# A change to a kernel

A Trainium2 kernel in Tile. Each change is traced through the code before it is run; then its result is given, and at the end why.

## The inputs

From the reference program:

~~~python
D_MODEL = 2048
BATCH = 1
SEQ = 256
DEPTH = 1
SB_HEADS = 8
SB_HEAD_DIM = 128
SB_WIDTH = SB_HEADS * SB_HEAD_DIM
Q_BLOCK = 128
S5_WIDTH = 1024
S5_GROUP = 16
S5_GROUPS = S5_WIDTH // S5_GROUP
S5_STATE = 64
ML_HEADS = 4
ML_HEAD_DIM = 256
ML_WIDTH = ML_HEADS * ML_HEAD_DIM
ML_CHUNK = 64
ML_CONV = 4
N_GROUPS = 4
EXPERTS_PER_GROUP = 8
N_EXPERTS = N_GROUPS * EXPERTS_PER_GROUP
TOP_K = 2
EXPERT_FF = 256
EPS = 1e-6
IN_SIZES = (SB_WIDTH, SB_WIDTH, SB_WIDTH,
            S5_WIDTH,
            ML_WIDTH, ML_WIDTH, ML_WIDTH, ML_WIDTH,
            ML_HEADS, ML_HEADS,
            D_MODEL, D_MODEL, D_MODEL)
IN_COLS = sum(IN_SIZES)
kernel_name = "hybrid_sb_s5_mlstm_hmoe_adaln"
~~~

The reference program's inputs, by name, type and shape:

~~~text
x: float32 [1, 256, 2048]
c: float32 [1, 2048]
norm_mix_g: float32 [1, 2048]
norm_moe_g: float32 [1, 2048]
final_g: float32 [2048]
w_ada: float32 [1, 2048, 12288]
b_ada: float32 [1, 12288]
w_in: float32 [1, 2048, 14344]
ml_conv: float32 [1, 4, 2048]
ml_i_bias: float32 [1, 4]
ml_f_bias: float32 [1, 4]
s5_lam_re: float32 [1, 64, 64]
s5_lam_im: float32 [1, 64, 64]
s5_log_dt: float32 [1, 64]
s5_b_re: float32 [1, 64, 64, 16]
s5_b_im: float32 [1, 64, 64, 16]
s5_c_re: float32 [1, 64, 16, 64]
s5_c_im: float32 [1, 64, 16, 64]
s5_d: float32 [1, 1024]
s5_w_glu: float32 [1, 1024, 1024]
p_sb: float32 [1, 1024, 2048]
p_s5: float32 [1, 1024, 2048]
p_ml: float32 [1, 1024, 2048]
w_out: float32 [1, 2048, 2048]
moe_w_group: float32 [1, 2048, 4]
moe_b_group: float32 [1, 4]
moe_w_router: float32 [1, 2048, 32]
moe_b_router: float32 [1, 32]
moe_w1: float32 [1, 32, 2048, 256]
moe_w3: float32 [1, 32, 2048, 256]
moe_w2: float32 [1, 32, 256, 2048]
~~~

## The kernel

This version passes the check below. Parts that the changes do not touch are left out, as marked.

~~~python
import math
from contextlib import ExitStack
import numpy as np
import concourse.bass as bass
import concourse.tile as tile
from concourse import mybir
from concourse._compat import with_exitstack
F32 = mybir.dt.float32
F32R = mybir.dt.float32r
I32 = mybir.dt.int32
AF = mybir.ActivationFunctionType
ALU = mybir.AluOpType
AX = mybir.AxisListType
PSUM = bass.MemoryType.PSUM
P = 128
D = 2048
T = 256
W = 1024
NE = 32
FF = 256
# ... lines 21 to 36 left out
def kernel_body(ctx: ExitStack, tc: tile.TileContext, A, out, dbg=None):
# ... lines 38 to 43 left out
    ps = pool("ps", bufs=4, space=PSUM)
    def psum(tag, name):
        return ps.tile([P, 512], F32, tag=tag, name=name)
# ... lines 47 to 73 left out
    hT = [cp.tile([P, 16, T], F32R, tag=f"H{i}", name=f"hT{i}") for i in range(2)]
    def load_raw(src_ap, shape, name, rp=None, bufs=None):
        raw = (rp or st).tile([P, 2048], F32, tag="raw", bufs=bufs, name=name)
# ... lines 77 to 86 left out
    def split(src, shape, name):
        hi = st.tile([P, 1024], F32R, tag="hi", name=name + "h")
        lo = st.tile([P, 1024], F32R, tag="lo", name=name + "l")
        names = "abc"[:len(shape)]
        kw = {names[i]: shape[i] for i in range(len(shape))}
        hv, lv = hi, lo
        if len(shape) > 1:
            pat = f"p ({' '.join(names)}) -> p {' '.join(names)}"
            hv, lv = hi.rearrange(pat, **kw), lo.rearrange(pat, **kw)
        nc.scalar.copy(out=hv, in_=src)
        nc.vector.tensor_tensor(out=lv, in0=src, in1=hv.bitcast(F32), op=ALU.subtract)
        return hv, lv
    def wsplit(src_ap, name):
        raw = load_raw(src_ap, (4, 512), name)
        parts = [split(raw[:, 2 * h:2 * h + 2, :], (2, 512), f"{name}_{h}") for h in range(2)]
        return lambda kk: (parts[kk // 2][0][:, kk % 2], parts[kk // 2][1][:, kk % 2])
    def mm3(o, lhs, rhs, start, stop, **kw):
        nc.tensor.matmul(o, lhsT=lhs[0], rhs=rhs[0], start=start, stop=False, **kw)
        nc.tensor.matmul(o, lhsT=lhs[0], rhs=rhs[1], start=False, stop=False, **kw)
        nc.tensor.matmul(o, lhsT=lhs[1], rhs=rhs[0], start=False, stop=stop, **kw)
# ... lines 107 to 110 left out
    class ChanChunk:
        def __init__(self, name, src, nk, mov, tag, evac):
            self.name, self.src, self.nj, self.mov, self.tag, self.evac = name, src, nk // 4, mov, tag, evac
        def step(self, j):
# ... lines 115 to 118 left out
            for kk in range(4):
                wh, wl = w(kk)
# ... lines 121 to 133 left out
    class TokChunk:
        def __init__(self, name, src, nk, mov, tag, evac):
            self.name, self.src, self.nj, self.mov, self.tag, self.evac = name, src, nk // 4, mov, tag, evac
        def run(self):
            b = [psum(self.tag, f"{self.name}_b{i}") for i in range(2)]
            for j in range(self.nj):
                w = wsplit(self.src(j), f"{self.name}_w{j}")
                for kk in range(4):
                    wh, wl = w(kk)
# ... lines 143 to 154 left out
    def transpose(o, i, n):
        nc.tensor.transpose(o, i, ident[:n, :n])
    def scoped(name, **kw):
        es = ExitStack()
        return es, es.enter_context(tc.tile_pool(name=name, bufs=1, reuse_waits="tile", **kw))
# ... lines 160 to 163 left out
    modc = cp.tile([P, 6, 16], F32, name="modc")
    G1 = cp.tile([P, 16], F32, name="G1")
    def ada_cols(v, acc, ncols, kcols):
        pt = psum("ms", f"adac{v}_{kcols}")
        n = ncols // 128
        for q in range(n):
            blk, kk = divmod(q, 4)
# ... lines 171 to 174 left out
    def ada_first(v, j):
        acc = pbp.tile([P, 1024], F32, tag="acc", bufs=1, name=f"acc{v}_{j}")
        a = acc[:, :512]
        for jr in range(4):
            raw = load_raw(A["w_ada"][512 * jr:512 * jr + 512, v * D + 512 * j:v * D + 512 * j + 512]
# ... lines 180 to 187 left out
    def ada_rest():
        for v in (2, 3, 4, 5):
            for half in range(2):
                acc = pbp.tile([P, 1024], F32, tag="acc", bufs=1, name=f"accr{v}_{half}")
                for jr in range(4):
                    for kp in range(2):
                        c0 = v * D + 1024 * half
                        raw = load_raw(A["w_ada"][512 * jr:512 * jr + 512, c0:c0 + 1024]
# ... lines 196 to 211 left out
        for tt in range(2):
            junk = st.tile([P, D], F32, tag="raw", name=f"junk{tt}")
            nc.scalar.activation(junk, x_sb[:, tt, :], AF.Square, accum_out=ss[:, tt:tt + 1])
        nc.scalar.activation(rstd, ss, AF.Sqrt, bias=eps_t, scale=1.0 / D)
        nc.vector.reciprocal(rstd, rstd)
        for tt in range(2):
            nc.vector.tensor_scalar(x_sb[:, tt, :], x_sb[:, tt, :], rstd[:, tt:tt + 1], None, op0=ALU.mult)
    def hT_block(j):
        sl = slice(4 * j, 4 * j + 4)
# ... lines 221 to 223 left out
        for kp in range(2):
            pt = psum("ms", f"xT{j}_{kp}").rearrange("p (k t) -> p k t", k=2)
            for q in range(2):
                kk = 2 * kp + q
# ... lines 228 to 230 left out
            for q in range(2):
                kk = 2 * kp + q
                k = 4 * j + kk
                nc.scalar.activation(h[:, kk, :], pt[:, q, :], AF.Identity, bias=modc[:, 0, k:k + 1],
                                     scale=G1[:, k:k + 1])
        nc.scalar.copy(out=hT[0][:, sl, :], in_=h)
# ... lines 237 to 239 left out
    def s5_params():
# ... lines 241 to 254 left out
        V = nc.vector
        xr, xi = t32(), t32()
        V.tensor_tensor(out=v2(xr), in0=v2(lre), in1=dtb, op=ALU.mult)
        V.tensor_tensor(out=v2(xi), in0=v2(lim), in1=dtb, op=ALU.mult)
# ... lines 259 to 276 left out
        V.tensor_tensor(out=cm1, in0=sh, in1=sh, op=ALU.mult)
# ... lines 278 to 284 left out
        V.tensor_tensor(out=em, in0=em, in1=xc, op=ALU.mult)
        V.tensor_tensor(out=mk, in0=xc, in1=xr, op=ALU.is_equal)
        V.tensor_scalar(em2, er, 1.0, None, op0=ALU.subtract)
        V.tensor_tensor(out=em, in0=em, in1=em2, op=ALU.subtract)
        V.tensor_tensor(out=em, in0=em, in1=mk, op=ALU.mult)
        V.tensor_tensor(out=em, in0=em, in1=em2, op=ALU.add)
        nr, ni, lr = t32(), t32(), t32()
        V.tensor_tensor(out=nr, in0=em, in1=cm1, op=ALU.mult)
        V.tensor_tensor(out=nr, in0=nr, in1=em, op=ALU.add)
        V.tensor_tensor(out=nr, in0=nr, in1=cm1, op=ALU.add)
        V.tensor_tensor(out=ni, in0=er, in1=sn, op=ALU.mult)
        V.tensor_scalar(lr, cm1, 1.0, None, op0=ALU.add)
        V.tensor_tensor(out=lr, in0=lr, in1=er, op=ALU.mult)
        dn, t1, cr, ci = t32(), t32(), t32(), t32()
        V.tensor_tensor(out=dn, in0=lre, in1=lre, op=ALU.mult)
        V.tensor_tensor(out=t1, in0=lim, in1=lim, op=ALU.mult)
        V.tensor_tensor(out=dn, in0=dn, in1=t1, op=ALU.add)
        V.reciprocal(dn, dn)
        V.tensor_tensor(out=cr, in0=nr, in1=lre, op=ALU.mult)
        V.tensor_tensor(out=t1, in0=ni, in1=lim, op=ALU.mult)
        V.tensor_tensor(out=cr, in0=cr, in1=t1, op=ALU.add)
        V.tensor_tensor(out=cr, in0=cr, in1=dn, op=ALU.mult)
        V.tensor_tensor(out=ci, in0=ni, in1=lre, op=ALU.mult)
        V.tensor_tensor(out=t1, in0=nr, in1=lim, op=ALU.mult)
        V.tensor_tensor(out=ci, in0=ci, in1=t1, op=ALU.subtract)
        V.tensor_tensor(out=ci, in0=ci, in1=dn, op=ALU.mult)
        pt = psum("ms", "s5c")
# ... lines 312 to 319 left out
        V.tensor_copy(out=LI, in_=pt[:, 32:64])
        V.tensor_scalar(LIn, pt[:, 32:64], -1.0, None, op0=ALU.mult)
        V.tensor_copy(out=cf, in_=pt[:, 64:128].rearrange("p (r j) -> p r j", r=2))
# ... lines 323 to 367 left out
        pt = psum("ms", "stgT")
        transpose(pt[:, :72], stg, 72)
        tapd = cp.tile([P, 72], F32, name="tapd")
        V.tensor_copy(out=tapd, in_=pt[:, :72])
        s5["tap"] = tapd[:, :64].rearrange("p (w c) -> p w c", w=4)
        s5["d"] = tapd[:, 64:72]
    def ev_copy(dst, c0, scale=None):
        def f(i, b):
            o = dst[:, c0 + 2 * i:c0 + 2 * i + 2, :]
            if scale is None:
                nc.scalar.copy(out=o, in_=b)
            else:
                nc.scalar.activation(o, b, AF.Copy, scale=scale)
        return f
    def ev_conv(dst, c0, q0):
        def f(i, b):
            for m in range(2):
# ... lines 385 to 389 left out
                for s in range(1, 4):
                    nc.vector.scalar_tensor_tensor(o[:, s:], b[:, m, :T - s], tap[:, 3 - s, col:col + 1],
                                                   o[:, s:], op0=ALU.mult, op1=ALU.add)
            o2 = dst[:, 2 * i:2 * i + 2, :]
            nc.scalar.activation(o2, o2, AF.Silu)
        return f
    def ev_tok(dst):
        def f(tt, b):
            nc.scalar.copy(out=dst[:, tt, :], in_=b)
        return f
    TB = 128
    def s5_run():
# ... lines 402 to 405 left out
        V = nc.vector
        for tb in range(T // TB):
# ... lines 408 to 410 left out
            for r in range(2):
                for u4 in range(2):
                    bank = [psum("ms", f"bub{tb}_{r}_{u4}_{q}").rearrange("p (u t) -> p u t", u=4)
                            for q in range(4)]
                    for uu in range(4):
                        ut = 4 * u4 + uu
                        for q in range(4):
                            sl = slice(32 * q, 32 * q + 32)
                            nc.tensor.matmul(bank[q][:, uu, :], lhsT=BT[sl, ut, r, :],
                                             rhs=u_sb[sl, ut, t0:t0 + TB], start=True, stop=True)
                    for q in range(4):
                        nc.scalar.copy(out=buv[:, r, 4 * u4:4 * u4 + 4, q, :], in_=bank[q])
                    yield
            for t in range(TB):
                cur = bu[:, :, :, t]
# ... lines 426 to 434 left out
                V.tensor_tensor(out=pp, in0=pp, in1=qq, op=ALU.add)
                V.tensor_tensor(out=cur, in0=cur, in1=pp, op=ALU.add)
# ... lines 437 to 440 left out
            for u4 in range(2):
                pt = psum("ms", f"yc{tb}_{u4}").rearrange("p (u t) -> p u t", u=4)
                for uu in range(4):
                    ut = 4 * u4 + uu
                    for q in range(4):
                        sl = slice(32 * q, 32 * q + 32)
# ... lines 447 to 449 left out
                for uu in range(4):
                    ut = 4 * u4 + uu
                    o = u_sb[:, ut, t0:t0 + TB]
                    V.scalar_tensor_tensor(o, o, s5["d"][:, ut:ut + 1], pt[:, uu, :], op0=ALU.mult, op1=ALU.add)
# ... lines 454 to 457 left out
        nc.scalar.copy(out=ygs[0], in_=yg)
        V.tensor_tensor(out=ygs[1], in0=yg, in1=ygs[0].bitcast(F32), op=ALU.subtract)
        s5["ygs"] = ygs
        yield
    def glu_chunk(c4, ysp):
        def ev(i, b):
            sg = pbp.tile([P, 2, T], F32, tag="sgb", bufs=2, name=f"glu{c4}_{i}")
# ... lines 465 to 467 left out
            nc.scalar.copy(out=ysp[0][:, c:c + 2, :], in_=sg)
            nc.vector.tensor_tensor(out=ysp[1][:, c:c + 2, :], in0=sg, in1=ysp[0][:, c:c + 2, :].bitcast(F32),
                                    op=ALU.subtract)
        ChanChunk(f"glu{c4}", rows_kp(A["s5_w_glu"], 512 * c4), 8, s5["ygs"], "mm", ev).run()
    ml = {}
    p1 = None
    def gates_chunk():
# ... lines 475 to 479 left out
        wh = p1.tile([P, 16, 8], F32R, name="wifh")
        wl = p1.tile([P, 16, 8], F32R, name="wifl")
        nc.scalar.copy(out=wh, in_=wif)
        nc.vector.tensor_tensor(out=wl, in0=wif, in1=wh.bitcast(F32), op=ALU.subtract)
# ... lines 484 to 486 left out
        pt = psum("ms", "gif")
        for k in range(16):
            mm3(pt[:8, :T], (wh[:, k, :], wl[:, k, :]), (hT[0][:, k, :], hT[1][:, k, :]), k == 0, k == 15)
        g8 = p1.tile([8, T], F32, name="g8")
        nc.scalar.activation(g8, pt[:8, :T], AF.Identity, bias=bias8)
# ... lines 492 to 494 left out
        V = nc.vector
        e4 = p1.tile([4, T], F32, name="e4")
        nc.scalar.activation(e4, f4, AF.Abs)
        nc.scalar.activation(e4, e4, AF.Exp, scale=-1.0)
        nc.scalar.activation(e4, e4, AF.Ln, bias=ones[:4, 0:1])
        V.scalar_tensor_tensor(f4, f4, 0.0, e4, op0=ALU.min, op1=ALU.subtract)
        on4 = cp.tile([4, T], F32, name="on4")
        nc.gpsimd.memset(on4, 1.0)
        V.tensor_tensor_scan(e4, on4, f4, 0.0, op0=ALU.mult, op1=ALU.add)
        F4 = e4
        a4 = i4
        V.tensor_tensor(out=a4, in0=i4, in1=F4, op=ALU.subtract)
        M4 = p1.tile([4, T], F32, name="M4")
        V.tensor_tensor_scan(M4, on4, a4, 0.0, op0=ALU.mult, op1=ALU.max)
        em4 = F4
        V.tensor_tensor(out=em4, in0=F4, in1=M4, op=ALU.add)
        nc.scalar.activation(em4, em4, AF.Exp, scale=-1.0)
        pa = psum("ms", "aT")
# ... lines 513 to 515 left out
        V.tensor_copy(out=acol, in_=pa[:, :8].rearrange("p (s h) -> p s h", s=2))
        ml["M4"], ml["em4"], ml["acol"] = M4, em4, acol
    SEG = ((0, 0, 256), (256, 128, 256))
    def mlstm_den(den_ps, h, hh, S):
        for s in range(2):
            o, t0, t1 = SEG[s]
            nc.tensor.matmul(den_ps[:4, t0:t1], lhsT=colsel[:, h, :], rhs=S[:, o:o + t1 - t0],
                             start=(hh == 0 and s == 0), stop=(hh == 1 and s == 1), skip_group_check=True)
    def mlstm_scores(qt, kt, h, hh):
        V = nc.vector
        pm = psum("ms", f"Mb{h}")
        nc.tensor.matmul(pm[:, :T], lhsT=sel4[:, h, :], rhs=ml["M4"], start=True, stop=True)
        E = p1.tile([P, 384], F32, tag="E", bufs=2, name=f"mlE{h}")
        for s in range(2):
            o, t0, t1 = SEG[s]
            V.tensor_scalar(E[:, o:o + t1 - t0], pm[:, t0:t1], ml["acol"][:, s, h:h + 1], 0.0,
                            op0=ALU.subtract, op1=ALU.max)
        nc.scalar.activation(E, E, AF.Exp, scale=-1.0)
        for o in (0, 256):
            V.tensor_tensor(out=E[:, o:o + 128], in0=E[:, o:o + 128], in1=le, op=ALU.mult)
        pk = psum("ms", f"kq{h}")
        for s in range(2):
            o, t0, t1 = SEG[s]
            for d in range(2):
                nc.tensor.matmul(pk[:, o:o + t1 - t0], lhsT=kt[:, 2 * hh + d, 128 * s:128 * s + 128],
                                 rhs=qt[:, 2 * hh + d, t0:t1], start=(d == 0), stop=(d == 1))
        S = p1.tile([P, 384], F32, tag="mlS", bufs=2, name=f"mlS{h}")
        V.scalar_tensor_tensor(S, pk[:, :384], 256.0 ** -0.5, E, op0=ALU.mult, op1=ALU.mult)
        return S
    def mlstm_out(h, hh, S, v_sb, o_sb, rec4, yd):
        V = nc.vector
        pn = psum("ms", f"num{h}").rearrange("p (v t) -> p v t", v=2)
        for vt in range(2):
            c0 = 256 * hh + 128 * vt
# ... lines 550 to 553 left out
        pr = psum("ms", f"rb{h}")
        nc.tensor.matmul(pr[:, :T], lhsT=sel4[:, h, :], rhs=rec4, start=True, stop=True)
        y = p1.tile([P, 2, T], F32, tag="mly", name=f"mly{h}")
        for vt in range(2):
            V.tensor_tensor(out=y[:, vt, :], in0=o_sb[:, 2 * hh + vt, :], in1=pr[:, :T], op=ALU.mult)
        V.tensor_tensor(out=y, in0=y, in1=pn, op=ALU.mult)
        nc.gpsimd.dma_start(out=yd[:, 2 * h:2 * h + 2, :], in_=y)
    def mlstm_rec(den_ps):
        V = nc.vector
        r4 = p1.tile([4, T], F32, tag="f4", name="r4")
        nc.scalar.activation(r4, den_ps[:4, :T], AF.Abs)
        V.tensor_tensor(out=r4, in0=r4, in1=ml["em4"], op=ALU.max)
        V.reciprocal(r4, r4)
        return r4
    def sb_head(h, hh, qt, kt, v_sb, yd):
        V = nc.vector
        pz = psum("ms", f"z{h}")
        for s in range(2):
            o, t0, t1 = SEG[s]
            nc.tensor.matmul(pz[:, o:o + t1 - t0], lhsT=kt[:, hh, 128 * s:128 * s + 128], rhs=qt[:, hh, t0:t1],
                             start=True, stop=True)
        z = pz[:, :384]
        l = p1.tile([P, 384], F32, tag="E", bufs=2, name=f"sbl{h}")
        nc.scalar.activation(l, z, AF.Abs)
        nc.scalar.activation(l, l, AF.Exp, scale=-1.0)
        nc.scalar.activation(l, l, AF.Ln, bias=ones[:, 0:1])
        sp = p1.tile([P, 384], F32, tag="sbs", bufs=2, name=f"sbs{h}")
        V.scalar_tensor_tensor(sp, z, 0.0, l, op0=ALU.max, op1=ALU.add)
        V.scalar_tensor_tensor(l, z, 0.0, l, op0=ALU.min, op1=ALU.subtract)
        for o in (0, 256):
            V.tensor_tensor(out=sp[:, o:o + 128], in0=sp[:, o:o + 128], in1=lt, op=ALU.mult)
        pr = psum("ms", f"rest{h}")
# ... lines 586 to 588 left out
        V.tensor_tensor(out=l, in0=l, in1=pr[:, :384], op=ALU.subtract)
# ... lines 590 to 592 left out
        py = psum("ms", f"sy{h}")
        for s in range(2):
            o, t0, t1 = SEG[s]
            nc.tensor.matmul(py[:, t0:t1], lhsT=v_sb[:, s, 128 * hh:128 * hh + 128], rhs=l[:, o:o + t1 - t0],
                             start=(s == 0), stop=(s == 1))
        y = p1.tile([P, T], F32, tag="sby", bufs=2, name=f"sby{h}")
        nc.scalar.copy(out=y, in_=py[:, :T])
# ... lines 600 to 607 left out
    early = [ChanChunk(f"u{i}", rows4(w_in, COL["u"] + 512 * i), 16, hT, "mm", ev_copy(u_sb, 4 * i))
# ... lines 609 to 618 left out
    for _ in s5g:
# ... lines 620 to 646 left out
    for i in range(2):
        mq, mk = qk_tile("mlq", i), qk_tile("mlk", i)
        for nm, t in (("mlq", mq), ("mlk", mk)):
            ChanChunk(f"{nm}{i}", rows4(w_in, COL[nm] + 512 * i), 16, hT, "mm",
                      ev_conv(t, 4 * i, 8 * (nm == "mlk"))).run()
        SS = [mlstm_scores(mq, mk, 2 * i + hh, hh) for hh in range(2)]
        mv = p1.tile([P, 2, 512], F32, tag=f"v{i}", name=f"mlv{i}")
        TokChunk(f"mlv{i}", rows4(w_in, COL["mlv"] + 512 * i), 16, hT, "mm", ev_tok(mv)).run()
        den = psum("ms", f"den{i}")
        for hh in range(2):
            mlstm_den(den, 2 * i + hh, hh, SS[hh])
        rec4 = mlstm_rec(den)
        mo = p1.tile([P, 4, T], F32, tag=f"o{i}", name=f"mlo{i}")
        ChanChunk(f"mlo{i}", rows4(w_in, COL["mlo"] + 512 * i), 16, hT, "mm", ev_sig(mo)).run()
        for hh in range(2):
            mlstm_out(2 * i + hh, hh, SS[hh], mv, mo, rec4, ymld)
    for i in range(2):
        sq, sk = qk_tile("sbq", i), qk_tile("sbk", i)
        for nm, t, sc in (("sbq", sq, 128.0 ** -0.5), ("sbk", sk, None)):
            ChanChunk(f"{nm}{i}", rows4(w_in, COL[nm] + 512 * i), 16, hT, "mm", ev_copy(t, 0, sc)).run()
        sv = p1.tile([P, 2, 512], F32, tag=f"v{i}", name=f"sbv{i}")
        TokChunk(f"sbv{i}", rows4(w_in, COL["sbv"] + 512 * i), 16, hT, "mm", ev_tok(sv)).run()
        for hh in range(4):
            todo.append(lambda h=4 * i + hh, hh=hh, sq=sq, sk=sk, sv=sv: sb_head(h, hh, sq, sk, sv, ysbd))
# ... lines 671 to 677 left out
    def ytiles(nm):
        return [pz["p"].tile([P, 8, T], F32R, tag=f"Y{i}", bufs=2, name=f"{nm}{i}") for i in range(2)]
    def yload(nm, yd):
        y = ytiles(nm)
        raw = load_raw(yd, (8, T), nm + "r")
        nc.scalar.copy(out=y[0], in_=raw)
        nc.vector.tensor_tensor(out=y[1], in0=raw, in1=y[0].bitcast(F32), op=ALU.subtract)
        return y
    def branch(bi, g, pmat, mk, late):
        ysp = None if late else mk()
        for c4 in range(4):
            sgs = []
            def ev_g(i, b, c4=c4, sgs=sgs):
                sg = pbp.tile([P, 2, T], F32, tag="sgb", bufs=2, name=f"sg{g}{c4}{i}")
                nc.scalar.activation(sg, b, AF.Sigmoid)
                sgs.append(sg)
            def ev_p(i, b, c4=c4, sgs=sgs):
# ... lines 695 to 699 left out
                else:
                    nc.vector.tensor_tensor(out=sg, in0=sg, in1=b, op=ALU.mult)
                    nc.vector.tensor_tensor(out=mt, in0=mt, in1=sg, op=ALU.add)
            ChanChunk(f"{g}{c4}", rows4(w_in, COL[g] + 512 * c4), 16, hT, "mm", ev_g).run()
            if ysp is None:
# ... lines 705 to 708 left out
            ChanChunk(f"p{g}{c4}", rows_kp(A[pmat], 512 * c4), 8, ysp, "mm", ev_p).run()
    branch(0, "g_ml", "p_ml", lambda: yload("yml", ymld), True)
    branch(1, "g_sb", "p_sb", lambda: yload("ysb", ysbd), False)
    for _ in s5r:
# ... lines 713 to 720 left out
    for _ in adag:
# ... lines 722 to 725 left out
    for c4 in range(4):
        sl = slice(4 * c4, 4 * c4 + 4)
        nc.scalar.copy(out=mh[0][:, sl, :], in_=mT[:, sl, :])
        nc.vector.tensor_tensor(out=mh[1][:, sl, :], in0=mT[:, sl, :], in1=mh[0][:, sl, :].bitcast(F32),
                                op=ALU.subtract)
# ... lines 731 to 733 left out
    V = nc.vector
    pd = pool("pd", bufs=1, reuse_waits="tile")
    x1 = pd.tile([P, 2, D], F32, name="x1")
    nc.sync.dma_start(out=x1, in_=A["x"].rearrange("(t p) d -> p t d", p=P))
    grow = dr.tile([2, D], F32, name="grow")
    def gate_row(i, v):
        nc.gpsimd.dma_start(out=grow[i].rearrange("(j q k) -> q j k", q=P, k=4),
                            in_=modc[:, v, :].rearrange("p (j k) -> p j k", k=4))
        dst = pd.tile([P, D], F32, tag="gb", name=f"gb{v}")
        nc.gpsimd.dma_start(out=dst, in_=grow[i].rearrange("(o c) -> o c", o=1).to_broadcast([P, D]))
        return dst
    gb1 = gate_row(0, 2)
    wr = pd.tile([P, 16, 36], F32, name="wr")
    for nm, n, o in (("moe_w_group", 4, 0), ("moe_w_router", 32, 4)):
        wt = pd.tile([P, 4, 4 * n], F32, tag="jk", bufs=2, name=f"{nm}_t")
        nc.gpsimd.dma_start(out=wt, in_=A[nm].rearrange("(j p k) c -> p j (k c)", p=P, k=4))
        nc.gpsimd.tensor_copy(out=wr[:, :, o:o + n], in_=wt.rearrange("p j (k c) -> p (j k) c", k=4))
    rb = pd.tile([1, 36], F32, name="rb")
    nc.gpsimd.dma_start(out=rb[:, 0:4], in_=A["moe_b_group"].rearrange("(o c) -> o c", o=1))
    nc.gpsimd.dma_start(out=rb[:, 4:36], in_=A["moe_b_router"].rearrange("(o c) -> o c", o=1))
    G2 = cp.tile([P, 16], F32, name="G2")
    V.scalar_tensor_tensor(G2, modc[:, 4, :], 1.0, gmoe.rearrange("p j k -> p (j k)"), op0=ALU.add, op1=ALU.mult)
    wg = pd.tile([P, 16, 36], F32, name="wg")
    V.tensor_tensor(out=wg, in0=wr, in1=G2[:, :, None].to_broadcast([P, 16, 36]), op=ALU.mult)
    ssp = cp.tile([P, 2, 4], F32, name="ssp")
    L2 = pd.tile([P, 36], F32, name="L2")
    def shift_logits():
        pt = psum("ms", "l2r")
        for k in range(16):
            nc.tensor.matmul(pt[:1, :36], lhsT=modc[:, 3, k:k + 1], rhs=wr[:, k, :], start=(k == 0), stop=(k == 15))
        row = pd.tile([1, 36], F32, name="l2row")
        V.tensor_tensor(out=row, in0=pt[:1, :36], in1=rb, op=ALU.add)
        pt = psum("ms", "l2b")
        nc.tensor.matmul(pt[:, :36], lhsT=ones[0:1, :], rhs=row, start=True, stop=True)
        V.tensor_copy(out=L2, in_=pt[:, :36])
    L1 = pd.tile([P, 2, 36], F32, name="L1")
    def ev_out(c4):
        def f(tt, b):
            sl = slice(512 * c4, 512 * c4 + 512)
            tmp = pd.tile([P, 512], F32, tag="jk", bufs=2, name=f"ot{c4}{tt}")
            V.tensor_tensor(out=tmp, in0=b, in1=gb1[:, sl], op=ALU.mult)
            V.tensor_tensor(out=x1[:, tt, sl], in0=x1[:, tt, sl], in1=tmp, op=ALU.add)
            sq = pd.tile([P, 512], F32, tag="sq", name=f"sq1_{c4}{tt}")
            nc.scalar.activation(sq, x1[:, tt, sl], AF.Square, accum_out=ssp[:, tt, c4:c4 + 1])
            pt = psum("ms", f"x1T{c4}{tt}").rearrange("p (k t) -> p k t", k=4)
            for kk in range(4):
                transpose(pt[:, kk, :], x1[:, tt, 512 * c4 + kk:512 * c4 + 512:4], P)
            xt = pd.tile([P, 4, 128], F32, tag="x1T", bufs=2, name=f"x1Ts{c4}{tt}")
            V.tensor_copy(out=xt, in_=pt)
            pt = psum("ms", f"logits{c4}{tt}")
            for kk in range(4):
                nc.tensor.matmul(pt[:, :36], lhsT=xt[:, kk, :], rhs=wg[:, 4 * c4 + kk, :], start=(kk == 0),
                                 stop=(kk == 3))
            if c4 == 0:
                V.tensor_copy(out=L1[:, tt, :], in_=pt[:, :36])
            else:
                V.tensor_tensor(out=L1[:, tt, :], in0=L1[:, tt, :], in1=pt[:, :36], op=ALU.add)
# ... lines 791 to 793 left out
    for c4 in range(4):
        TokChunk(f"wo{c4}", rows_kp(A["w_out"], 512 * c4), 16, mh, "mm", ev_out(c4)).run()
    def rstd_of(ssparts, nm):
        r = cp.tile([P, 2], F32, name=nm)
        V.tensor_reduce(out=r, in_=ssparts, axis=AX.X, op=ALU.add)
        nc.scalar.activation(r, r, AF.Sqrt, bias=eps_t, scale=1.0 / D)
# ... lines 800 to 803 left out
    def sm(shape, nm):
        return pd.tile(shape, F32, name=nm)
    lg = sm([P, 2, 36], "lg")
    for tt in range(2):
        V.scalar_tensor_tensor(lg[:, tt, :], L1[:, tt, :], r2[:, tt:tt + 1], L2, op0=ALU.mult,
                               op1=ALU.add)
    G = lg[:, :, 0:4]
    E = lg[:, :, 4:36].rearrange("p t (g e) -> p t g e", g=4)
    def first_max(src, n, iot, nm):
        mx = sm([P, 2], nm + "mx")
        V.tensor_reduce(out=mx, in_=src, axis=AX.X, op=ALU.max)
        oh = sm([P, 2, n], nm + "oh")
        mn = sm([P, 2], nm + "mn")
        V.tensor_tensor(out=oh, in0=src, in1=mx[:, :, None].to_broadcast([P, 2, n]), op=ALU.is_equal)
        V.scalar_tensor_tensor(oh, oh, -100.0, iot[:, None, :].to_broadcast([P, 2, n]), op0=ALU.mult, op1=ALU.add)
        V.tensor_reduce(out=mn, in_=oh, axis=AX.X, op=ALU.min)
        V.tensor_tensor(out=oh, in0=oh, in1=mn[:, :, None].to_broadcast([P, 2, n]), op=ALU.is_equal)
        return mx, oh
    gm, oh = first_max(G, 4, iota4, "g")
    prk = psum("ms", "rank")
    nc.tensor.matmul(prk[:, 0:4], lhsT=lt, rhs=oh[:, 0, :], start=True, stop=True)
    nc.tensor.matmul(prk[:, 4:8], lhsT=ones, rhs=oh[:, 0, :], start=True, stop=False)
    nc.tensor.matmul(prk[:, 4:8], lhsT=lt, rhs=oh[:, 1, :], start=False, stop=True)
    xs = [cp.tile([P, 2, D], F32R, tag=f"H{i}", name=f"xs{i}") for i in range(2)]
    def xs_piece(tt, c):
        sl = slice(1024 * c, 1024 * c + 1024)
        nc.scalar.activation(xs[0][:, tt, sl], x1[:, tt, sl], AF.Copy, scale=r2[:, tt:tt + 1])
        V.scalar_tensor_tensor(xs[1][:, tt, sl], x1[:, tt, sl], r2[:, tt:tt + 1], xs[0][:, tt, sl].bitcast(F32),
                               op0=ALU.mult, op1=ALU.subtract)
    xs_piece(0, 0)
    rk4 = sm([P, 2, 4], "rk4")
    V.tensor_tensor(out=rk4, in0=prk[:, :8].rearrange("p (t g) -> p t g", t=2), in1=oh, op=ALU.mult)
    rank = sm([P, 2], "rank_t")
    V.tensor_reduce(out=rank, in_=rk4, axis=AX.X, op=ALU.add)
    sel = pd.tile([P, 2, 4, 128], F32R, name="sel")
    def sel_group(g):
        for tt in range(2):
            V.tensor_scalar(sel[:, tt, g, :], iota, rank[:, tt:tt + 1], oh[:, tt, g:g + 1], op0=ALU.is_equal,
                            op1=ALU.mult)
    sel_group(0)
# ... lines 844 to 873 stand in the diff
    gw = sm([P, 2], "gw")
    V.tensor_reduce(out=gw, in_=ex, axis=AX.X, op=ALU.add)
    V.reciprocal(gw, gw)
    eg4 = sm([P, 2, 8, 4], "eg4")
    V.tensor_tensor(out=eg4, in0=E.rearrange("p t g e -> p t e g"),
                    in1=oh[:, :, None, :].to_broadcast([P, 2, 8, 4]), op=ALU.mult)
    eg = sm([P, 2, 8], "eg")
    V.tensor_reduce(out=eg, in_=eg4, axis=AX.X, op=ALU.add)
    v1, oh1 = first_max(eg, 8, iota8, "e1")
    e2 = sm([P, 2, 8], "e2")
    V.scalar_tensor_tensor(e2, oh1, -3.0e38, eg, op0=ALU.mult, op1=ALU.add)
    v2, oh2 = first_max(e2, 8, iota8, "e2_")
    dd = sm([P, 2], "dd")
    V.tensor_tensor(out=dd, in0=v2, in1=v1, op=ALU.subtract)
    nc.scalar.activation(dd, dd, AF.Exp)
    w1t = sm([P, 2], "w1t")
    V.tensor_scalar(w1t, dd, 1.0, None, op0=ALU.add)
    V.reciprocal(w1t, w1t)
    V.tensor_tensor(out=w1t, in0=w1t, in1=gw, op=ALU.mult)
    V.tensor_tensor(out=dd, in0=dd, in1=w1t, op=ALU.mult)
    V.tensor_tensor(out=oh1, in0=oh1, in1=w1t[:, :, None].to_broadcast([P, 2, 8]), op=ALU.mult)
    V.tensor_tensor(out=oh2, in0=oh2, in1=dd[:, :, None].to_broadcast([P, 2, 8]), op=ALU.mult)
    within = sm([P, 2, 8], "within")
    V.tensor_tensor(out=within, in0=oh1, in1=oh2, op=ALU.add)
    gg = pd.tile([P, 4, 8], F32, name="gg")
    def slot_gates(g):
        pg = psum("ms", f"gg{g}")
        for tt in range(2):
            nc.tensor.matmul(pg[:, :8], lhsT=sel[:, tt, g, :].bitcast(F32), rhs=within[:, tt, :],
                             start=(tt == 0), stop=(tt == 1))
        V.tensor_copy(out=gg[:, g, :], in_=pg[:, :8])
    def sel_T(g):
        pt = psum("ms", f"selT{g}")
        for tt in range(2):
            transpose(pt[:, 128 * tt:128 * tt + 128], sel[:, tt, g, :].bitcast(F32), P)
        o = pd.tile([P, T], F32R, tag="selT", bufs=2, name=f"selTs{g}")
        nc.scalar.copy(out=o, in_=pt[:, :T])
        return o
# ... lines 912 to 914 left out
    cnt_ps = psum("ms", "cnt")
    for tt in range(2):
        nc.tensor.matmul(cnt_ps[:1, 0:4], lhsT=ones[:, 0:1], rhs=oh[:, tt, :], start=(tt == 0), stop=(tt == 1))
    big = pd.tile([1, 4], F32, name="big")
    cnt2 = pd.tile([1, 2], F32, name="cnt2")
    V.tensor_reduce(out=cnt2[:, 0:1], in_=cnt_ps[:1, 0:4], axis=AX.X, op=ALU.max)
    V.tensor_scalar(big, cnt_ps[:1, 0:4], 128.5, 8.0, op0=ALU.is_ge, op1=ALU.mult)
    V.tensor_tensor(out=big, in0=big, in1=iota4[:1], op=ALU.mult)
    V.tensor_reduce(out=cnt2[:, 1:2], in_=big, axis=AX.X, op=ALU.max)
    cnti = pd.tile([1, 2], I32, name="cnti")
    V.tensor_copy(out=cnti, in_=cnt2)
    nraw = [0]
    def moe_raw(name):
        nraw[0] += 1
        rp = st if nraw[0] % 5 in (0, 2, 4) else pd
        return rp.tile([P, 2048], F32, tag="raw", bufs=3 if rp is st else 2, name=name)
    def moe_w13(e, j):
        raw = moe_raw(f"w13_{e}_{j}").rearrange("p (w k f) -> p w k f", w=2, k=4)
        for wi, nm in enumerate(("moe_w1", "moe_w3")):
            nc.sync.dma_start(out=raw[:, wi], in_=A[nm][e, 512 * j:512 * j + 512, :]
                              .rearrange("(p k) f -> p k f", k=4))
        parts = [split(raw[:, :, 2 * h:2 * h + 2, :].rearrange("p w k f -> p k w f"), (2, 2, 256),
                       f"w13_{e}_{j}_{h}") for h in range(2)]
# ... lines 938 to 988 stand in the diff
        V.tensor_tensor(out=t, in0=py[c], in1=gb2[:, sl], op=ALU.mult)
        nc.scalar.copy(out=yh[0][:, sl], in_=t)
        V.tensor_tensor(out=yh[1][:, sl], in0=t, in1=yh[0][:, sl].bitcast(F32), op=ALU.subtract)
    def combine(lhs, rhs, nm, c, after=None):
        sl = slice(512 * c, 512 * c + 512)
        for tt in range(2):
            pt = psum("ms", f"sc{nm}{tt}{c}")
            for i, r in enumerate(rhs):
                nc.tensor.matmul(pt, lhsT=lhs[:, 128 * tt:128 * tt + 128], rhs=r[:, sl],
                                 start=(i == 0), stop=(i == len(rhs) - 1))
            V.tensor_tensor(out=x1[:, tt, sl], in0=x1[:, tt, sl], in1=pt, op=ALU.add)
            if after is not None:
                after(c, tt, sl)
    def overflow():
        load = dict(min_val=0, skip_runtime_bounds_check_because="counted in the kernel")
        _, (nmax,) = nc.values_load_multi_w_load_instructions(cnti[0:1, 0:1], max_val=T, **load)
        with tc.If(nmax > 128):
            _, (e0,) = nc.values_load_multi_w_load_instructions(cnti[0:1, 1:2], engines=[mybir.EngineType.SP],
                                                                max_val=24, **load)
            rk2 = pd.tile([P, 2], F32, name="rk2")
            V.tensor_scalar(rk2, rank, 128.0, None, op0=ALU.subtract)
            so = pd.tile([P, 2, 128], F32R, tag="x1T", bufs=2, name="so")
            for tt in range(2):
                V.tensor_scalar(so[:, tt, :], iota, rk2[:, tt:tt + 1], None, op0=ALU.is_equal)
            soT = pd.tile([P, T], F32, tag="x1T", bufs=2, name="soT")
            pt = psum("ms", "soTp")
            for tt in range(2):
                transpose(pt[:, 128 * tt:128 * tt + 128], so[:, tt, :].bitcast(F32), P)
            nc.scalar.copy(out=soT, in_=pt[:, :T])
            go = pd.tile([P, 8], F32, name="go")
            pt = psum("ms", "gop")
# ... lines 1020 to 1023 left out
            xo = pd.tile([P, 16, P], F32, tag="XG0", bufs=2, name="xo")
            for k in range(16):
                c0 = 512 * (k // 4) + k % 4
                pt = psum("ms", f"xo{k}")
                for i in range(2):
                    for tt in range(2):
                        nc.tensor.matmul(pt[:, :128], lhsT=xs[i][:, tt, c0:c0 + 509:4], rhs=so[:, tt, :],
                                         start=(i == 0 and tt == 0), stop=(i == 1 and tt == 1))
                nc.scalar.activation(xo[:, k, :], pt[:, :128], AF.Identity, bias=modc[:, 3, k:k + 1],
                                     scale=G2[:, k:k + 1])
            py2 = [psum("mm", f"yo{c}") for c in range(4)]
            for el in range(8):
                ph = psum("ms", f"ho{el}")
                for j in range(4):
                    raw = st.tile([P, 2048], F32, tag="raw", name=f"o13_{el}_{j}")
                    rv = raw.rearrange("p (w k f) -> p w k f", w=2, k=4)
                    for wi, nm in enumerate(("moe_w1", "moe_w3")):
                        nc.sync.dma_start(out=rv[:, wi], in_=A[nm][bass.ds(e0 + el, 1), 512 * j:512 * j + 512, :]
                                          .rearrange("o (p k) f -> p (o k) f", k=4))
                    for kk in range(4):
                        k = 4 * j + kk
                        nc.tensor.matmul(ph, lhsT=xo[:, k, :], rhs=rv[:, :, kk, :], start=(k == 0), stop=(k == 15))
                s1 = pd.tile([P, FF], F32, tag="s1", bufs=2, name=f"so1_{el}")
                nc.scalar.activation(s1, ph[:, :FF], AF.Silu)
                V.scalar_tensor_tensor(s1, ph[:, FF:], go[:, el:el + 1], s1, op0=ALU.mult, op1=ALU.mult)
                pt = psum("ms", f"hoT{el}")
                for f in range(2):
                    transpose(pt[:, 128 * f:128 * f + 128], s1[:, 128 * f:128 * f + 128], P)
                ho = pd.tile([P, 2, P], F32, tag="hh0", bufs=2, name=f"ho_{el}")
                nc.scalar.copy(out=ho, in_=pt[:, :T].rearrange("p (f s) -> p f s", f=2))
                for f in range(2):
                    raw = st.tile([P, 2048], F32, tag="raw", name=f"o2_{el}_{f}")
                    nc.sync.dma_start(out=raw, in_=A["moe_w2"][bass.ds(e0 + el, 1), 128 * f:128 * f + 128, :]
                                      .rearrange("o p n -> p (o n)"))
                    for c in range(4):
                        nc.tensor.matmul(py2[c], lhsT=ho[:, f, :], rhs=raw[:, 512 * c:512 * c + 512],
                                         start=(el == 0 and f == 0), stop=(el == 7 and f == 1))
            yo = pd.tile([P, D], F32, tag="XG1", bufs=2, name="yo")
            for c in range(4):
                V.tensor_tensor(out=yo[:, 512 * c:512 * c + 512], in0=py2[c], in1=gb2[:, 512 * c:512 * c + 512],
# ... lines 1064 to 1089 stand in the diff
    nc.gpsimd.dma_start(out=fg, in_=A["final_g"].rearrange("(o c) -> o c", o=1).to_broadcast([P, D]))
    ss3 = cp.tile([P, 2, 4], F32, name="ss3")
# ... lines 1092 to 1098 stand in the diff
    r3 = rstd_of(ss3, "r3")
    for tt in range(2):
        for h in range(2):
            sl = slice(1024 * h, 1024 * h + 1024)
            V.scalar_tensor_tensor(x1[:, tt, sl], x1[:, tt, sl], r3[:, tt:tt + 1], fg[:, sl], op0=ALU.mult,
                                   op1=ALU.mult)
            nc.sync.dma_start(out=out[128 * tt:128 * tt + 128, sl], in_=x1[:, tt, sl])
_SHAPES = dict(
    x=(T, D), c=(D,), norm_mix_g=(D,), norm_moe_g=(D,), final_g=(D,), w_ada=(D, 6 * D), b_ada=(6 * D,),
    w_in=(D, 14344), ml_conv=(4, 2 * W), ml_i_bias=(4,), ml_f_bias=(4,), s5_lam_re=(64, 64), s5_lam_im=(64, 64),
    s5_log_dt=(64,), s5_b_re=(64, 64, 16), s5_b_im=(64, 64, 16), s5_c_re=(64, 16, 64), s5_c_im=(64, 16, 64),
    s5_d=(W,), s5_w_glu=(W, W), p_sb=(W, D), p_s5=(W, D), p_ml=(W, D), w_out=(D, D), moe_w_group=(D, 4),
    moe_b_group=(4,), moe_w_router=(D, 32), moe_b_router=(32,), moe_w1=(NE, D, FF), moe_w3=(NE, D, FF),
    moe_w2=(NE, FF, D))
def kernel(**inputs):
    import concourse.bacc as bacc
    from concourse.bass_utils import run_bass_kernel_spmd
    nc = bacc.Bacc("TRN2", target_bir_lowering=False, num_devices=1)
    arrays, args = {}, {}
    for name, shape in list(_SHAPES.items()) + [("consts", (P, CONST_COLS))]:
# ... lines 1119 to 1122 left out
    out = nc.dram_tensor("out_0_dram", (T, D), F32, kind="ExternalOutput").ap()
# ... lines 1124 to 1126 left out
    return r.results[0]["out_0_dram"].reshape(1, T, D)
~~~

## The check

Each version is built for the chip and then run in the instruction-level simulator with its race detector on. The run must end, and the outputs must be finite and agree with the reference within bounds. A version can fail by a data race, a semaphore race, a deadlock, NaN or inf, wrong values, a read of memory that it has not written, or a refusal by the build. The simulator fills memory that was never written with NaN and refuses most reads of bytes that still belong to an earlier tile. Tile gives a tile its slot at its first write; tiles of one tag take their slots in the order in which the code first writes them, while other ready work may be reordered; a deadlock over slots is found when the kernel is built.

## Change 1, to the kernel above

~~~diff
--- before.py
+++ after.py
@@ -844,30 +844,31 @@
     xs_piece(1, 0)
     xs_piece(0, 1)
     xs_piece(1, 1)
-    def gather(g):
-        XG = [pd.tile([P, 16, P], F32R, tag=f"XG{i}", bufs=2, name=f"XG{i}_{g}") for i in range(2)]
-        for j in range(4):
-            pt = psum("ms", f"xg{g}{j}").rearrange("p (k s) -> p k s", k=4)
-            for kk in range(4):
-                for i in range(2):
-                    for tt in range(2):
-                        nc.tensor.matmul(pt[:, kk, :], lhsT=xs[i][:, tt, 512 * j + kk:512 * j + 512:4],
-                                         rhs=sel[:, tt, g, :], start=(i == 0 and tt == 0),
-                                         stop=(i == 1 and tt == 1))
-            h = pd.tile([P, 4, P], F32, tag="x1T", bufs=2, name=f"hg{g}{j}")
-            for kk in range(4):
-                k = 4 * j + kk
-                if kk % 2 == 0:
-                    nc.scalar.activation(h[:, kk, :], pt[:, kk, :], AF.Identity, bias=modc[:, 3, k:k + 1],
-                                         scale=G2[:, k:k + 1])
-                else:
-                    V.tensor_scalar(h[:, kk, :], pt[:, kk, :], G2[:, k:k + 1], modc[:, 3, k:k + 1], op0=ALU.mult,
-                                    op1=ALU.add)
-            xh, xl = (XG[i][:, 4 * j:4 * j + 4, :] for i in range(2))
-            nc.scalar.copy(out=xh, in_=h)
-            V.tensor_tensor(out=xl, in0=h, in1=xh.bitcast(F32), op=ALU.subtract)
-        return XG
-    XG = gather(0)
+    def gather_tiles(g):
+        return [pd.tile([P, 16, P], F32R, tag=f"XG{i}", bufs=2, name=f"XG{i}_{g}") for i in range(2)]
+    def gather(XG, g, j):
+        pt = psum("ms", f"xg{g}{j}").rearrange("p (k s) -> p k s", k=4)
+        for kk in range(4):
+            for i in range(2):
+                for tt in range(2):
+                    nc.tensor.matmul(pt[:, kk, :], lhsT=xs[i][:, tt, 512 * j + kk:512 * j + 512:4],
+                                     rhs=sel[:, tt, g, :], start=(i == 0 and tt == 0),
+                                     stop=(i == 1 and tt == 1))
+        h = pd.tile([P, 4, P], F32, tag="x1T", bufs=2, name=f"hg{g}{j}")
+        for kk in range(4):
+            k = 4 * j + kk
+            if kk % 2 == 0:
+                nc.scalar.activation(h[:, kk, :], pt[:, kk, :], AF.Identity, bias=modc[:, 3, k:k + 1],
+                                     scale=G2[:, k:k + 1])
+            else:
+                V.tensor_scalar(h[:, kk, :], pt[:, kk, :], G2[:, k:k + 1], modc[:, 3, k:k + 1], op0=ALU.mult,
+                                op1=ALU.add)
+        xh, xl = (XG[i][:, 4 * j:4 * j + 4, :] for i in range(2))
+        nc.scalar.copy(out=xh, in_=h)
+        V.tensor_tensor(out=xl, in0=h, in1=xh.bitcast(F32), op=ALU.subtract)
+    XG = gather_tiles(0)
+    for j in range(4):
+        gather(XG, 0, j)
     ex = sm([P, 2, 4], "ex")
     V.tensor_tensor(out=ex, in0=G, in1=gm[:, :, None].to_broadcast([P, 2, 4]), op=ALU.subtract)
     nc.scalar.activation(ex, ex, AF.Exp)
@@ -938,51 +939,51 @@
         def get(kk):
             return tuple(parts[kk // 2][i][:, kk % 2].rearrange("p w f -> p (w f)") for i in range(2))
         return get
-    def expert_in(e, XG):
-        g, el = divmod(e, 8)
-        ph = psum("ms", f"h{e}")
-        for j in range(4):
-            w = moe_w13(e, j)
+    class Expert:
+        def __init__(self, e, XG):
+            self.e, self.XG = e, XG
+            self.g, self.el = divmod(e, 8)
+            self.ph = psum("ms", f"h{e}")
+        def step_in(self, j):
+            w = moe_w13(self.e, j)
             for kk in range(4):
                 k = 4 * j + kk
-                mm3(ph, (XG[0][:, k, :], XG[1][:, k, :]), w(kk), k == 0, k == 15)
-        s1 = pd.tile([P, FF], F32, tag="s1", bufs=2, name=f"s1_{e}")
-        nc.scalar.activation(s1, ph[:, :FF], AF.Silu)
-        V.scalar_tensor_tensor(s1, ph[:, FF:], gg[:, g, el:el + 1], s1, op0=ALU.mult, op1=ALU.mult)
-        pt = psum("ms", f"hT{e}")
-        for f in range(2):
-            transpose(pt[:, 128 * f:128 * f + 128], s1[:, 128 * f:128 * f + 128], P)
-        hh = [pd.tile([P, 2, 128], F32R, tag=f"hh{i}", bufs=2, name=f"hh{i}_{e}") for i in range(2)]
-        pv = pt[:, :256].rearrange("p (f s) -> p f s", f=2)
-        nc.scalar.copy(out=hh[0], in_=pv)
-        V.tensor_tensor(out=hh[1], in0=pv, in1=hh[0].bitcast(F32), op=ALU.subtract)
-        return hh
-    def expert_out(e, hh, py):
-        el = e % 8
-        w = []
-        for f in range(2):
+                mm3(self.ph, (self.XG[0][:, k, :], self.XG[1][:, k, :]), w(kk), k == 0, k == 15)
+        def hidden(self):
+            e, ph = self.e, self.ph
+            s1 = pd.tile([P, FF], F32, tag="s1", bufs=2, name=f"s1_{e}")
+            nc.scalar.activation(s1, ph[:, :FF], AF.Silu)
+            V.scalar_tensor_tensor(s1, ph[:, FF:], gg[:, self.g, self.el:self.el + 1], s1, op0=ALU.mult, op1=ALU.mult)
+            self.s1 = s1
+        def hidden_T(self):
+            e, s1 = self.e, self.s1
+            pt = psum("ms", f"hT{e}")
+            for f in range(2):
+                transpose(pt[:, 128 * f:128 * f + 128], s1[:, 128 * f:128 * f + 128], P)
+            self.hh = hh = [pd.tile([P, 2, 128], F32R, tag=f"hh{i}", bufs=2, name=f"hh{i}_{e}") for i in range(2)]
+            pv = pt[:, :256].rearrange("p (f s) -> p f s", f=2)
+            nc.scalar.copy(out=hh[0], in_=pv)
+            V.tensor_tensor(out=hh[1], in0=pv, in1=hh[0].bitcast(F32), op=ALU.subtract)
+        def step_out(self, f, py):
+            e, el, hh = self.e, self.el, self.hh
             raw = moe_raw(f"w2_{e}_{f}")
             nc.sync.dma_start(out=raw, in_=A["moe_w2"][e, 128 * f:128 * f + 128, :])
-            w.append(raw)
-        for f in range(2):
             for half in range(2):
-                wh, wl = split(w[f][:, 1024 * half:1024 * half + 1024], (1024,), f"w2s_{e}_{f}_{half}")
+                wh, wl = split(raw[:, 1024 * half:1024 * half + 1024], (1024,), f"w2s_{e}_{f}_{half}")
                 for c in range(2):
                     sl = slice(512 * c, 512 * c + 512)
                     mm3(py[2 * half + c], (hh[0][:, f], hh[1][:, f]), (wh[:, sl], wl[:, sl]),
                         el == 0 and f == 0, el == 7 and f == 1)
-    def last_out(e, hh, py):
-        w = []
-        for half in range(2):
+        def last_out(self, half, py):
+            e, hh = self.e, self.hh
             raw = moe_raw(f"w2_{e}_{half}").rearrange("p (f c) -> p f c", f=2)
             nc.sync.dma_start(out=raw, in_=A["moe_w2"][e, :, 1024 * half:1024 * half + 1024]
                               .rearrange("(f p) c -> p f c", p=P))
-            w.append(raw)
-        for c in range(4):
-            sl = slice(512 * (c % 2), 512 * (c % 2) + 512)
-            wh, wl = split(w[c // 2][:, :, sl], (2, 512), f"w2s_{e}_{c}")
-            for f in range(2):
-                mm3(py[c], (hh[0][:, f], hh[1][:, f]), (wh[:, f], wl[:, f]), False, f == 1)
+            for c in (2 * half, 2 * half + 1):
+                sl = slice(512 * (c % 2), 512 * (c % 2) + 512)
+                wh, wl = split(raw[:, :, sl], (2, 512), f"w2s_{e}_{c}")
+                for f in range(2):
+                    mm3(py[c], (hh[0][:, f], hh[1][:, f]), (wh[:, f], wl[:, f]), False, f == 1)
     def evac(yh, g, py, c):
         sl = slice(512 * c, 512 * c + 512)
         t = pd.tile([P, 512], F32, tag="jk", bufs=2, name=f"yt{g}_{c}")
@@ -1064,26 +1065,43 @@
                                 op=ALU.mult)
             for c in range(4):
                 combine(soT, [yo], "o", c)
-    pend = None
-    for g in range(4):
-        py = [psum("mm", f"y{g}_{c}") for c in range(4)]
-        cur, XGn = XG, None
-        for el in range(8):
-            e = 8 * g + el
-            hh = expert_in(e, cur)
-            (last_out if e == NE - 1 else expert_out)(e, hh, py)
-            if el == 0 and pend is not None:
-                sT = sel_T(g - 1)
-                for c in range(4):
-                    combine(sT, pend, str(g - 1), c)
-            if el == 4 and g < 3:
+    def ytiles2(g):
+        return [pd.tile([P, D], F32R, tag=f"Y{i}", name=f"yh{i}_{g}") for i in range(2)]
+    XGs = {0: XG}
+    ex = Expert(0, XG)
+    ex.step_in(0)
+    pend = py = None
+    for e in range(NE):
+        g, el = divmod(e, 8)
+        done = el == 0 and g > 0
+        if done:
+            pend = ytiles2(g - 1)
+        for j in range(1, 4):
+            ex.step_in(j)
+            if done:
+                for c in ((0, 1), (2,), (3,))[j - 1]:
+                    evac(pend, g - 1, py, c)
+        ex.hidden()
+        if el == 0:
+            py = [psum("mm", f"y{g}_{c}") for c in range(4)]
+        if done:
+            sT = sel_T(g - 1)
+        if el in (1, 2) and g > 0:
+            for c in (2 * el - 2, 2 * el - 1):
+                combine(sT, pend, str(g - 1), c)
+        if 3 <= el <= 6 and g < 3:
+            if el == 3:
+                XGs[g + 1] = gather_tiles(g + 1)
                 slot_gates(g + 1)
-                XG = gather(g + 1)
-        if g < 3:
-            pend = [pd.tile([P, D], F32R, tag=f"Y{i}", name=f"yh{i}_{g}") for i in range(2)]
-            for c in range(4):
-                evac(pend, g, py, c)
-        if g == 2:
+            gather(XGs[g + 1], g + 1, el - 3)
+        cur = ex
+        if e + 1 < NE:
+            ex = Expert(e + 1, XGs[(e + 1) // 8])
+            ex.step_in(0)
+        cur.hidden_T()
+        for f in range(2):
+            (cur.last_out if e == NE - 1 else cur.step_out)(f, py)
+        if e == 27:
             overflow()
     sT = sel_T(3)
     fg = pd.tile([P, D], F32, tag="XG0", bufs=2, name="fg")
@@ -1092,7 +1110,7 @@
     def square(c, tt, sl):
         sq = pd.tile([P, 512], F32, tag="sq", name=f"sq{tt}{c}")
         nc.scalar.activation(sq, x1[:, tt, sl], AF.Square, accum_out=ss3[:, tt, c:c + 1])
-    pend = [pd.tile([P, D], F32R, tag=f"Y{i}", name=f"yh{i}_3") for i in range(2)]
+    pend = ytiles2(3)
     for c in range(4):
         evac(pend, 3, py, c)
         combine(sT, pend, "3", c, square)
~~~

### Trace

1. The diff, hunk by hunk.
   - Gather: `gather(g)` becomes `gather_tiles(g)` plus `gather(XG, g, j)`, touching tags `XG0`/`XG1` (bufs=2), `x1T` (bufs=2) and `ms` PSUM.
   - Expert: the expert functions become a class with `step_in`, `hidden`, `hidden_T`, `step_out`, `last_out`, touching `ms`, `s1`, `hh0`/`hh1`, `raw`, `hi`, `lo` and the four `mm` banks in `py`.
   - Loop: one loop over 32 experts. Expert e+1's first step is pulled ahead of `hidden_T(e)`; the evacuation of group g-1 moves into the next group; `py` is made at `el == 0` after `hidden`; gather is spread over `el` 3 to 6; `overflow()` moves to `if e == 27`.
   - Tail: `ytiles2(3)` replaces the inline list, tags `Y0`/`Y1`.

2. Gather. For group 0 the four calls `gather(XG, 0, j)` write `XG[i][:, 4j:4j+4, :]` for j = 0..3, which is 16 of 16 rows. For group 1, `XGs[1]` is made at e = 3 and the calls run at e = 3, 4, 5, 6 with j = 0, 1, 2, 3. Is everything written before `Expert(8, XGs[1])`, which is built at the end of e = 7? The last piece is j = 3 at e = 6, so it is. Slots: `XGs[2]` is first written at e = 11, when group 0's last reader (e = 7) is already in the code before it; two slots hold groups 1 and 2. This closes.

3. The name `ex`. It is first the softmax tile, then `ex = Expert(0, XG)`. Do any reads of the tile come later? `V.tensor_reduce(out=gw, in_=ex, ...)` comes before the loop and was traced with the tile. No later printed line wants the tile, so the rebinding is harmless.

4. The `ms` slots. `pool("ps", bufs=4, space=PSUM)` with tags `ms` and `mm` gives 4 + 4 banks of `[P, 512]` F32, 2 KiB each; the Trainium skill's PSUM page gives 8 banks per partition, so the two tags fill PSUM. Does holding two `ph` starve the others? In trip e, `ph(e+1)` is first written in `ex.step_in(0)`, after `cur.hidden()` has read `ph(e)` for the last time. Only `hT{e}` is first written between that and `hidden` of e+1. Combine, gather and gate tiles come between `hidden` and the next `Expert`, and each is read out promptly. At most two `ms` tiles are needed together, so this closes.

5. Accumulation in `ph`. `step_in(0)` starts with k = 0, `start=True`; k = 15 stops in `step_in(3)`. Other matmuls come in between, but into other tiles and so other banks. Nothing clears the open group's bits.

6. `py` in the ordinary group change, e = 8. `evac(pend, 0, py, c)` runs for c = 0, 1 after j = 1, c = 2 after j = 2, c = 3 after j = 3, with the old list. Then `ex.hidden()`, and `py = [psum("mm", ...)]` binds group 1, first written in `step_out(0, py)`. All four readers of `y0_c` come earlier, so the four `mm` slots come free. `pend` is combined at e = 9 (c = 0, 1) and e = 10 (c = 2, 3), after `sT` at e = 8; `Y` tiles are next first written at e = 16. `selT` has two buffers and one live tile. These close.

7. `hh` and weights. `hidden_T` writes both `hh` before `step_out` reads them. `step_out(f)` now loads and splits one raw at a time, so it holds fewer raw tiles than before. `last_out(0)` covers c = 0, 1, `last_out(1)` c = 2, 3; the group started at e = 24 and each bank stops at f = 1. Indices close.

8. `overflow()` at e = 27. Here g = 3, el = 3. Which tiles hold `mm`? At e = 24, `py = [psum("mm", f"y3_{c}") ...]`, and `step_out(0, py)` of e = 24 wrote all four with `start=True` (`el == 0 and f == 0`). By e = 27 all four slots belong to `y3_0..y3_3`, and they are still accumulating: experts 28 to 31 add to them, and the last reader is `evac(pend, 3, py, c)` in the tail.
   Inside the block: `py2 = [psum("mm", f"yo{c}") for c in range(4)]`, first written by `nc.tensor.matmul(py2[c], ...)` at el = 0, f = 0. That asks for four more `mm` slots, with `bufs=4`.
   In the old code `overflow()` ran after `evac(pend, 2, py, c)` and before group 3's first `step_out`, so the slots were free.

9. Can the tail run first and free the slots? The `yo` matmuls need a release of `y3_c`, which needs the tail `evac`, which needs the matmuls of experts 28 to 31. Those need `raw` tiles of `st`: `moe_raw` sends counts with remainder 0, 2, 4 there, and every later expert uses several. The block first writes `raw` tiles `o13_{el}_{j}` and `o2_{el}_{f}` of the same pool and tag, earlier in code order, so later `raw` tiles wait for them. The `o2_0_0` and later tiles are in turn consumed by the `yo` matmuls that wait. The `ms` tag gives the same order, since `ho{el}` precedes `h29`. Also the `tc.If` is scheduled as one unit, so the block cannot be half done while outside instructions proceed. The cycle is: `yo` waits for `y3`, `y3` waits for experts 28 to 31, and those wait for the block.
   Does an untaken branch at run time help? No: slots are assigned when the kernel is built, whatever `nmax` turns out to be.

10. Other tags in the block: `XG0`/`XG1` have group 2 finished, so `xo` and `yo` find a slot beside group 3; `hh0`, `s1` and `x1T` each have finished users. Only `mm` is stuck. `pend` of group 2 was combined by e = 26, so `x1` is in order.

11. Weighing. No data hazard or unwritten read was found; the indices, `Y`, `XG` and `ms` lifetimes close. The demand for eight live `mm` tiles on four slots is certain on every schedule, because the branch body must be placed before the work that would free them. The forecast is a deadlock over slots, found when the kernel is built.

Verdict before the run: it deadlocks (chance of passing: 4 in 100).

### Result

The version deadlocked.

~~~text
DeadlockException: Deadlock detected!
Tile soTp_16662 (needed by I-16652, BassTileConditionalBlock from kernel.py::1006) is waiting for a slot of tag 'ms' of pool 'ps' (bufs=4); only 1 of that tag's slots is held (by h28_16570), but this control-flow block can't start until as many are free as its body uses.
Tile w13_29_1_17340 (needed by I-17341, InstDMACopy from kernel.py::935) is waiting for a slot of tag 'raw' of pool 'pd' (bufs=2); all of that tag's slots are held by w13_28_2_17216, w13_29_0_17266.
If the tiles on a line above must be live at the same time, raise bufs= for their tag or give some of them another tag.
  line 1142, in kernel: with tile.TileContext(nc) as tc:
~~~

## Trying a fix

The message says that the conditional block of `overflow()` cannot start: its body wants all four `ms` slots, and `h28` holds one. At e = 27, `ex = Expert(e + 1, ...)` and `ex.step_in(0)` open `h28` before `if e == 27:`; its steps 1 to 3 follow the block. The `raw` line of pool `pd` is a consequence. Step 4 missed this all-at-once demand; the `mm` clash of step 8 waits behind it. A repair that leaves the body's `ms` and `mm` tiles as they are needs a point with no `ph` open and all `mm` banks free. After `ex.hidden()` at e = 24, `h24` is read, `y2_0` to `y2_3` are evacuated and `y3_0` is unwritten. Only `s1_24` then shares a two-buffer tag of the body, so the body's `s1` takes `jk`, which is idle there. After `hidden_T`, `hh0_24` would clash instead.

~~~diff
--- before.py
+++ after.py
@@ -1045,5 +1045,5 @@
                         k = 4 * j + kk
                         nc.tensor.matmul(ph, lhsT=xo[:, k, :], rhs=rv[:, :, kk, :], start=(k == 0), stop=(k == 15))
-                s1 = pd.tile([P, FF], F32, tag="s1", bufs=2, name=f"so1_{el}")
+                s1 = pd.tile([P, FF], F32, tag="jk", bufs=2, name=f"so1_{el}")
                 nc.scalar.activation(s1, ph[:, :FF], AF.Silu)
                 V.scalar_tensor_tensor(s1, ph[:, FF:], go[:, el:el + 1], s1, op0=ALU.mult, op1=ALU.mult)
@@ -1083,4 +1083,6 @@
                     evac(pend, g - 1, py, c)
         ex.hidden()
+        if e == 24:
+            overflow()
         if el == 0:
             py = [psum("mm", f"y{g}_{c}") for c in range(4)]
@@ -1102,6 +1104,4 @@
         for f in range(2):
             (cur.last_out if e == NE - 1 else cur.step_out)(f, py)
-        if e == 27:
-            overflow()
     sT = sel_T(3)
     fg = pd.tile([P, D], F32, tag="XG0", bufs=2, name="fg")
~~~

At the new point all four `ms`, all four `mm`, both `jk`, both `x1T` and both `hh0` slots can come free from earlier work, and `XG0`/`XG1` each need one slot beside group 3. `jk` already has 512 columns, so 256 add no space. `x1` only receives its additions in another order. The remaining risk is a tag held by a left-out line, or a fault after e = 27 that the deadlock hid. That risk looks small. Chance of passing: 88 in 100.

The patched version passed the check.

The run confirms that the kernel builds and passes with `overflow()` right after `ex.hidden()` at e = 24; the patched version was not run on a chip. The patch cures the fault and keeps every prefetch of the change. In the cause, "Only `s1_24` then shares a two-buffer tag of the body" is false: `XG0_3` and `XG1_3` are live in such tags too, with one slot left for `xo` and for `yo`. No run tested the `jk` hunk alone.

## Why change 1 failed

The deciding rule is in the message: a control-flow block starts only when each tag has as many free slots as its body uses for the tiles first written in it. With `bufs=4`, three free `ms` slots were too few. In the old code `overflow()` stood between two experts, after group 2 was evacuated, so no expert was open there. The build found the deadlock, so no program exists.

The trace in hindsight. The outcome was reached by another resource: steps 8 and 9 blamed `mm`, while the message names `ms`, held by `h28`. The order over `st` `raw` tiles in step 9 fits. The `y3_` demand is real by the message's rule (four banks held, `py2` asks four), but the message does not name it; the patched version lacks it.

Step 4 is false: "Only `hT{e}` is first written between that and `hidden` of e+1"; at e = 27 the block's `ms` tiles, from `soTp`, come there too. So is "At most two `ms` tiles are needed together": one held plus the block's four makes five. Step 10, "Only `mm` is stuck": `ms` is stuck too. Step 11 repeats the error of step 4 when it says that the `ms` lifetimes close.

To carry over. When a change moves a conditional block, or opens a tile before the block that is still used after it, list every tile open across it, prefetched work included, and compare the free slots of each tag with what the block's body uses, since it must have them all before it starts.
